# A change to a kernel

A Trainium2 kernel in raw Bass. Each change is traced through the code before it is run; then its result is given, and at the end why.

## The inputs

From the reference program:

~~~python
D_MODEL = 1024
BATCH = 1
SEQ = 512
DEPTH = 1
PLE_DIM = 256
SGU_WIDTH = D_MODEL
SGU_CHUNK = 128
SGU_GROUPS = 8
SGU_GROUP_WIDTH = SGU_WIDTH // SGU_GROUPS
V_DIM = 128
MLA_HEADS = D_MODEL // V_DIM
QK_NOPE = 128
QK_ROPE = 64
QK_DIM = QK_NOPE + QK_ROPE
Q_LORA = 384
KV_LORA = 256
ROPE_THETA = 10000.0
Q_BLOCK = 128
N_EXPERTS = 64
N_GROUPS = 8
EXPERTS_PER_GROUP = N_EXPERTS // N_GROUPS
TOPK_GROUPS = 4
TOP_K = 8
EXPERT_FF = 256
SHARED_FF = 256
ROUTED_SCALE = 2.5
NORM_EPS = 1e-6
LN_EPS = 1e-5
NEG_INF = -1e30
kernel_name = 'hybrid_sgu_mla_moe_block'
_drawn_inputs = setup_inputs
def setup_inputs(seed: int = 0) -> dict:
    key = jax.random.key(seed)
    ks = iter(jax.random.split(key, 48))
    f32 = jnp.float32
    L = DEPTH
    def nrm(shape, fan_in):
        return jax.random.normal(next(ks), shape, f32) * (fan_in ** -0.5)
    def gain(shape):
        return 1.0 + 0.05 * jax.random.normal(next(ks), shape, f32)
    def small(shape, s):
        return s * jax.random.normal(next(ks), shape, f32)
    in_width = sum(_in_sizes())
    x = jax.random.normal(next(ks), (BATCH, SEQ, D_MODEL), f32)
    p = jax.random.normal(next(ks), (L, BATCH, SEQ, PLE_DIM), f32)
    offsets = jax.random.randint(next(ks), (BATCH, 1), 0, 4096, dtype=jnp.int32)
    positions = offsets + jnp.arange(SEQ, dtype=jnp.int32)[None, :]
    return {
        'x': x,
        'p': p,
        'positions': positions,
        'g_mix': gain((L, D_MODEL)),
        'w_in': nrm((L, D_MODEL, in_width), D_MODEL),
        'sgu_ln_g': gain((L, SGU_WIDTH)),
        'sgu_ln_b': small((L, SGU_WIDTH), 0.02),
        'sgu_w': nrm((L, SGU_GROUPS, SGU_CHUNK, SGU_CHUNK), SGU_CHUNK),
        'sgu_b': small((L, SGU_GROUPS, SGU_CHUNK), 0.02),
        'mla_g_qa': gain((L, Q_LORA)),
        'mla_w_qb': nrm((L, Q_LORA, MLA_HEADS * QK_DIM), Q_LORA),
        'mla_g_kva': gain((L, KV_LORA)),
        'mla_w_kvb': nrm((L, KV_LORA, MLA_HEADS * (QK_NOPE + V_DIM)), KV_LORA),
        'qk_g_q_nope': gain((L, QK_NOPE)),
        'qk_g_k_nope': gain((L, QK_NOPE)),
        'qk_g_q_rope': gain((L, QK_ROPE)),
        'qk_g_k_rope': gain((L, QK_ROPE)),
        'w_o': nrm((L, D_MODEL, D_MODEL), D_MODEL),
        'g_ffn': gain((L, D_MODEL)),
        'w_router': nrm((L, D_MODEL, N_EXPERTS), D_MODEL),
        'b_router': small((L, N_EXPERTS), 0.01),
        'w_exp_gate': nrm((L, N_EXPERTS, D_MODEL, EXPERT_FF), D_MODEL),
        'w_exp_up': nrm((L, N_EXPERTS, D_MODEL, EXPERT_FF), D_MODEL),
        'w_exp_down': nrm((L, N_EXPERTS, EXPERT_FF, D_MODEL), EXPERT_FF),
        'w_sh_gate': nrm((L, D_MODEL, SHARED_FF), D_MODEL),
        'w_sh_up': nrm((L, D_MODEL, SHARED_FF), D_MODEL),
        'w_sh_down': nrm((L, SHARED_FF, D_MODEL), SHARED_FF),
        'g_ple_in': gain((L, D_MODEL)),
        'w_ple_gate': nrm((L, D_MODEL, D_MODEL), D_MODEL),
        'w_ple_proj': nrm((L, PLE_DIM, D_MODEL), PLE_DIM),
        'g_ple_out': gain((L, D_MODEL)),
    }
def setup_inputs(seed=0):
    import zlib
    import numpy as np
    out = dict(_drawn_inputs(seed))
    spreads = {}
    factors = {'qk_g_q_rope': 2.764, 'g_ple_in': 8.0, 'g_ple_out': 2.88}
    for name, (base, spread) in spreads.items():
        noise = np.random.default_rng([zlib.crc32(name.encode()), seed]).standard_normal(out[name].shape)
        drawn = base * np.exp(spread * noise) if base else spread * noise
        out[name] = jnp.asarray(drawn.astype(out[name].dtype))
    for name, factor in factors.items():
        out[name] = (out[name] * factor).astype(out[name].dtype)
    return out
~~~

## The kernel

This version passes the check below. Parts that the changes do not touch are left out, as marked.

~~~python
import concourse.bass as bass
from concourse import mybir
from contextlib import ExitStack
import numpy as np
def hybrid_block_kernel(nc, a, out):
    F32, F32R, BF16 = mybir.dt.float32, mybir.dt.float32r, mybir.dt.bfloat16
    I32, U32 = mybir.dt.int32, mybir.dt.uint32
    ALU, ACT, AX = mybir.AluOpType, mybir.ActivationFunctionType, mybir.AxisListType
    P = 128
    SEQ, D = a["x"].shape[1], a["x"].shape[2]
    NT, KD = SEQ // P, D // P
    PLE = a["p"].shape[3]
    G = a["sgu_w"].shape[1]
    QL, KVL = a["mla_w_qb"].shape[1], a["mla_w_kvb"].shape[1]
    NOPE, ROPE = a["qk_g_q_nope"].shape[1], a["qk_g_q_rope"].shape[1]
    H = a["mla_w_qb"].shape[2] // (NOPE + ROPE)
    QK, VD, HR = NOPE + ROPE, P, ROPE // 2
    E = a["w_router"].shape[2]
    FF = a["w_exp_gate"].shape[3]
# ... lines 20 to 25 left out
    KQ, KKV, KF = QL // P, KVL // P, FF // P
    OFF_U, OFF_V, OFF_LAT, OFF_GA, OFF_GB = 0, D, 2 * D, 2 * D + LAT, 3 * D + LAT
    NA = H * NT
    RING = 4
    WGU, WDN = KD * 2 * FF, KF * D
    WEXP = WGU + WDN
    NS = 104
    NPASS_MAX = -(-SEQ // NS)
# ... lines 34 to 38 left out
    with ctx:
        def sb(name, width, dt=F32):
            return ctx.enter_context(nc.sbuf_tensor(name, [P, width], dt))
        def sb2(name, width):
            with nc.sbuf_tensor(name + "_r", [P, width], F32R) as alias:
                pass
            t = sb(name, width)
            return t, alias
        def sem(name):
            return ctx.enter_context(nc.semaphore(name))
        def v2(t, at, x, y):
            return t[:, at:at + x * y].rearrange("p (x y) -> p x y", x=x)
# ... lines 51 to 53 left out
        x = v2(xr_, 0, NT, D)
        hT_, hT_r_ = sb2("hT", KD * SEQ)
        hT = v2(hT_, 0, KD, SEQ)
        V = v3(hT_, 0, NT, H, VD)
        hT_hi = v2(hT_r_, 0, KD, SEQ)
        win, win_r = sb2("win", 2 * 4096)
        ya_ = sb("ya", NT * D)
        ya = v2(ya_, 0, NT, D)
        xg = [ya_[:, i * D:(i + 1) * D] for i in range(2)]
        yo = [ya_[:, (2 + i) * D:(3 + i) * D] for i in range(2)]
        arena, arena_r = sb2("arena", RING * WEXP)
# ... lines 65 to 83 left out
        whi_r = v2(arena_r, o_kT, KD, 512)
# ... lines 85 to 109 left out
        h2s = [arena[:, z2 + (2 + i) * D:z2 + (3 + i) * D] for i in range(4)]
        wgu = [arena[:, r * WEXP:r * WEXP + WGU].rearrange("p (g k f) -> p k g f", g=2, k=KD)
               for r in range(RING)]
        wdn = [v2(arena, r * WEXP + WGU, KF, D) for r in range(RING)]
# ... lines 114 to 121 stand in the diff
        wo_hi = [[t_[:, o:o + 512] for t_, o in wo_at[c * KD:(c + 1) * KD]] for c in range(2)]
# ... lines 123 to 131 stand in the diff
        pbuf = v2(work, 0, NT, PLE)
        rt = [v3(work, 2 * D + i * 256, NT, 2, HR) for i in range(2)]
        qrot = [v3(work, i * 512, NT, 2, ROPE) for i in range(2)]
        kprot = v3(work, 512, NT, 2, ROPE)
# ... lines 136 to 139 left out
        ident, tri, ones = sb("ident", P), sb("tri", P), sb("ones", P)
# ... lines 141 to 152 left out
        sidx = [sb(f"sidx{i}", 1, U32) for i in range(2)]
        slots = [sm[:, 180 + 3 * i:183 + 3 * i] for i in range(4)]
        wt = [z[:, 2:3] for z in slots]
        rows = sb("rows", P)
        ROWS = [("positions", NT), ("g_mix", KD), ("g_ple_in", KD), ("sgu_b", G), ("mla_g_qa", KQ),
# ... lines 158 to 160 left out
        for name, n in ROWS:
            first = sum(len_ for _, len_ in ROWS[:len(col)])
# ... lines 163 to 167 left out
        addc = sm[:, 36:38]
# ... lines 169 to 192 left out
        bank = [ctx.enter_context(nc.psum_tensor(f"bank{i}", [P, 512], F32)) for i in range(8)]
# ... lines 194 to 197 left out
        win_ready = [sem(f"win_ready{i}") for i in range(2)]
# ... lines 199 to 219 left out
        sh_gu, sh_silu, sh_a, sh_at, sh_aT, sh_dn, sh_y = (sem(f"sh_{n}") for n in ("gu", "silu", "a", "at", "aT", "dn", "y"))
        held = sem("held")
        xg_zero = sem("xg_zero")
        w_gu = [sem(f"w_gu{r}") for r in range(RING)]
        w_dn = [sem(f"w_dn{r}") for r in range(RING)]
# ... lines 225 to 231 stand in the diff
        yt_ld = [sem(f"yt_loaded{n}") for n in range(2 * NT)]
        pn_ld, yt_add, yt_red = [sem(f"pn_loaded{t}") for t in range(NT)], sem("yt_add"), sem("yt_red")
# ... lines 234 to 243 left out
        assert T_H3 % 2 == 0 and T_H2 % 2 == 0
        P_SGU, P_Q, P_KV, P_WO, P_PLE = 40, 48, 64, 80, 88
        W_Q, W_KV, W_WO, W_SHDN, W_SHGU, W_GATE = 10, 14, 18, 20, 21, 22
        def chunk_width(w):
            return (QL, KVL + ROPE)[w] if w < 2 else 512
        def win_at(w):
            return (w % 2) * 4096
        def qkv_width(s):
            return KQ * 2 * QK if s < 4 else KKV * 512
        def qkv_chunk(t_, s, part):
            first = win_at(W_Q + s) + part * 2048
            return t_[:, first:first + qkv_width(s)]
        def last_P(w):
            if w < W_Q:
                return 4 * (w + 1)
            if w < W_KV:
                return P_Q + 4 * (w - W_Q + 1)
# ... lines 261 to 269 left out
        def at(b, q, per_expert, c):
            val = b * int(E * per_expert) + c if b is not None else c
            return val if q is None else q * int(RING * per_expert) + val
# ... lines 273 to 279 left out
        def _(sp):
            for t in range(NT):
                sp.dma_start(x[:, t, :], a["x"][0, t * P:(t + 1) * P, :]).then_inc(ld_x[t], 16)
            def free(w):
# ... lines 284 to 287 left out
            def chunk(w, dst, src):
                if w >= 2:
                    free(w - 2)
                sp.dma_start(dst, src).then_inc(win_ready[w % 2], 16)
            def small_loads():
# ... lines 293 to 297 left out
                sp.dma_start(lng, bc(a["sgu_ln_g"][0], D)).then_inc(ld_ln, 16)
                sp.dma_start(lnb, bc(a["sgu_ln_b"][0], D)).then_inc(ld_ln, 16)
            cols = [(OFF_LAT, QL), (OFF_LAT + QL, KVL + ROPE)]
            for off in (OFF_V, OFF_U, OFF_GA, OFF_GB):
                cols += [(off, 512), (off + 512, 512)]
            def small(dst, src):
                sp.dma_start(dst, src).then_inc(ld_small, 16)
            sp.dma_start(pos_i, a["positions"][0].rearrange("(t p) -> t p", p=P)).then_inc(ld_pos, 16)
            first = NT
            for name, n in ROWS[1:]:
                src = a[name][0] if name == "sgu_b" else a[name][0].rearrange("(k p) -> k p", p=P)
                sp.dma_start(rows[first:first + n, :], src).then_inc(ld_pos, 16)
                first += n
            for w, (off, n) in enumerate(cols):
                if w == 2:
                    small_loads()
                chunk(w, v2(win, win_at(w), KD, n),
                      w_in[:, off:off + n].rearrange("(k p) n -> p k n", p=P))
            for c in range(4):
                w = W_Q + c
                chunk(w, v2(win, win_at(w), KQ, 2 * QK),
                      a["mla_w_qb"][0][:, c * 2 * QK:(c + 1) * 2 * QK].rearrange("(k p) n -> p k n", p=P))
            for c in range(4):
                w = W_KV + c
                chunk(w, v2(win, win_at(w), KKV, 512),
                      a["mla_w_kvb"][0][:, c * 512:(c + 1) * 512].rearrange("(k p) n -> p k n", p=P))
            for c in range(2):
# ... lines 325 to 335 stand in the diff
            sp.wait_ge(ya_add, NA)
            sp.wait_ge(kp_rot, 1)
            sp.dma_start(gffn, bc(a["g_ffn"][0], D)).then_inc(ld_late, 16)
            sp.dma_start(gpo, bc(a["g_ple_out"][0], D)).then_inc(ld_late, 16)
            sp.dma_start(pbuf, a["p"][0, 0].rearrange("(t q) n -> q t n", q=P)).then_inc(ld_p, 16)
            sp.dma_start(wpj, a["w_ple_proj"][0].rearrange("(k p) n -> p k n", p=P)).then_inc(ld_pj, 16)
            free(W_SHGU - 2)
            for g, name in enumerate(("w_sh_gate", "w_sh_up")):
                at0 = win_at(W_SHGU) + g * KD * FF
                sp.dma_start(win[:, at0:at0 + KD * FF],
# ... lines 346 to 375 stand in the diff
                if t >= 2:
                    sp.wait_ge(yt_red, t - 1)
                rows_of_tile = y_dram[t * P * TOPK:(t + 1) * P * TOPK, :].rearrange("(q s) n -> q (s n)", q=P)
                for i in range(2):
                    half = slice(i * YT // 2, (i + 1) * YT // 2)
                    sp.dma_start(yt[t][:, half], rows_of_tile[:, half]).then_inc(yt_ld[2 * t + i], 16)
                if t == 1:
                    for i in range(2):
                        sp.wait_ge(gath[i], n_pass * (16 * E // 2) + 16)
                for u in ((), (0,), (1,), (2, 3))[t]:
                    sp.dma_start(ya[:, u, :], pn_dram[u * P:(u + 1) * P, :]).then_inc(pn_ld[u], 16)
# ... lines 387 to 393 left out
        def _(pool):
# ... lines 395 to 467 left out
            for n in range(NA):
                h, i = divmod(n, NT)
                pool.wait_ge(o_ready, n + 1)
                dst = ya[:, i, h * VD:(h + 1) * VD]
                pool.tensor_tensor(dst, dst, otmp[n % 2], ALU.add).then_inc(ya_add, 1)
                (c, k), low_part = divmod(n // 2, KD), n % 2
                if n == 0:
                    pool.wait_ge(tr_done, T_K)
                if k == 0 and not low_part:
                    pool.wait_ge(win_ready[c], win_count(W_WO + c))
                w_ = v2(win, win_at(c), KD, 512)[:, k, :]
                if not low_part:
                    pool.tensor_copy(wo_hi[c][k], w_).then_inc(wo_hi_r, 1)
                else:
                    pool.wait_ge(wo_hi_r, n // 2 + 1)
                    pool.tensor_tensor(v2(win_r, win_at(c), KD, 512)[:, k, :], w_, wo_hi[c][k].bitcast(F32),
                                       ALU.subtract).then_inc(wo_lo_r, 1)
            for t in range(NT):
                pool.wait_ge(ple_n, t + 1)
                pool.dma_start(pn_dram[t * P:(t + 1) * P, :], ya[:, t, :]).then_inc(pn_st, 16)
# ... lines 488 to 493 left out
            def gather_rows(j):
                pool.sem_inc(held, 1)
# ... lines 496 to 502 left out
            def gather(b, q, j):
                pool.wait_ge(idx_ready, at(b, q, 1, j + 1))
                if q is not None or j >= 2:
# ... lines 506 to 512 stand in the diff
                                        yo[j % 2][0:NS], None,
# ... lines 514 to 520 left out
            n_pass = pool.value_load(nb_i, min_val=1, max_val=NPASS_MAX)
# ... lines 522 to 532 left out
            for t in range(NT):
                z = yt[t]
                for i, pairs in enumerate((((2, 3), (2, 1)), ((6, 7),))):
                    pool.wait_ge(yt_ld[2 * t + i], 16)
                    for m, (to, from_) in enumerate(pairs):
                        dst = z[:, to * D:(to + 1) * D]
# ... lines 539 to 543 left out
        def _(act):
            def hT_evac(t):
                for T in (T_H + 2 * t, T_H + 2 * t + 1):
                    act.wait_ge(tr_done, T + 1)
                    act.activation(hT_hi[:, 4 * (T % 2):4 * (T % 2) + 4, t * P:(t + 1) * P],
                                   bank[4 + T % 2][:, :].rearrange("p (k q) -> p k q", k=4), ACT.Copy).then_inc(hT_hi_ready, 1)
            def split(w):
                n = chunk_width(w)
                act.wait_ge(win_ready[w % 2], win_count(w))
                for k in range(KD):
                    if w >= 1:
                        act.wait_ge(whi_used, KD * (w - 1) + k + 1)
                    act.activation(whi_r[:, k, 0:n], v2(win, win_at(w), KD, n)[:, k, :], ACT.Copy,
                                   scale=gmix[:, k:k + 1]).then_inc(hi_ready, 1)
            for t in range(NT):
                act.wait_ge(ld_x[t], 16)
                act.activation(hst[t], x[:, t, :], ACT.Square, accum_out=st[0][:, t:t + 1]).then_inc(rms_sq, 1)
                act.wait_ge(rms_ms, t + 1)
# ... lines 562 to 570 left out
            def evac(w, t):
                act.wait_ge(pj_done, 4 * w + t + 1)
                b_ = bank[t]
# ... lines 574 to 695 left out
            def ple_evac(n):
                t, half = divmod(n, 2)
                act.wait_ge(pj_done, P_PLE + n + 1)
                b_ = bank[(P_PLE + n) % 4]
# ... lines 700 to 722 left out
            for m in range(NT + 1):
                if m < NT:
# ... lines 725 to 727 left out
                    act.activation(sg, bank[2 + m % 2][:, 0:FF], ACT.Silu).then_inc(sh_silu, 1)
# ... lines 729 to 731 left out
                if m >= 1:
                    act.wait_ge(sh_at, m)
                    if m >= 3:
# ... lines 735 to 740 stand in the diff
            def step(b, q, j):
                free = q is None
                if not free or 1 <= j <= E:
                    n = j - 1
                    act.wait_ge(at_done, at(b, q, 1, n + 1))
                    if not free or n >= 2:
# ... lines 747 to 752 stand in the diff
                        act.wait_ge(a_ready, at(b, q, 1, j))
# ... lines 754 to 761 stand in the diff
                        act.wait_ge(dn_done, at(b, q, 1, j - 1))
                    for k in range(KF):
                        act.activation(wdn_hi[j % 2][:, k, :], wdn[j % RING][:, k, :], ACT.Copy).then_inc(dn_hi, 1)
# ... lines 765 to 773 stand in the diff
                with act.Fori(0, Q_LOOP) as q:
                    for j in range(5, 5 + RING):
# ... lines 776 to 779 left out
                    act.wait_ge(scat[i], at(b, None, 8, 16 * E // 2))
# ... lines 781 to 787 stand in the diff
                for half in range(2):
# ... lines 789 to 809 left out
        def _(dve):
# ... lines 811 to 821 left out
            def h_evac(t):
                for half in range(2):
# ... lines 824 to 826 left out
                    for k0, k1, lo in hT_lo:
                        if k0 // 4 == half:
                            last = dve.tensor_tensor(lo[:, :, q], half_T(T)[:, k0 % 4:k0 % 4 + k1 - k0, :],
                                                     hT_hi[:, k0:k1, q].bitcast(F32), ALU.subtract)
                    last.then_inc(tr_free[T % 2], 1)
            def split(w):
                n = chunk_width(w)
                for k in range(KD):
                    dve.wait_ge(hi_ready, KD * w + k + 1)
                    dve.scalar_tensor_tensor(v2(win_r, win_at(w), KD, n)[:, k, :], v2(win, win_at(w), KD, n)[:, k, :],
                                             gmix[:, k:k + 1], whi_r[:, k, 0:n].bitcast(F32), ALU.mult, ALU.subtract).then_inc(lo_ready, 1)
            for t in range(NT):
                dve.wait_ge(rms_sq, t + 1)
                mean(st[1][:, t:t + 1], st[0][:, t:t + 1], D, EPS).then_inc(rms_ms, 1)
                dve.wait_ge(rms_rt, t + 1)
                link(dve.reciprocal(st[3][:, t:t + 1], st[2][:, t:t + 1]))
                dve.tensor_scalar(hst[t], x[:, t, :], st[3][:, t:t + 1], None, ALU.mult).then_inc(rms_x, 1)
# ... lines 844 to 981 left out
            for t in range(NT):
                for c in range(2):
                    n = P_WO + 2 * t + c
                    dve.wait_ge(pj_done, n + 1)
                    dst = x[:, t, c * 512:(c + 1) * 512]
# ... lines 987 to 997 left out
                dve.scalar_tensor_tensor(h2s[t].rearrange("q (k p) -> q p k", k=KD), by_block(x[:, t, :]),
                                         st[3][:, t:t + 1], by_block(gffn), ALU.mult, ALU.mult).then_inc(h2_n, 1)
            h2T_evac(NT - 1)
            def sh_hidden(m):
                dve.wait_ge(sh_silu, m + 1)
                if m >= 2:
# ... lines 1004 to 1015 stand in the diff
            link(last)
            dve.wait_ge(const_pool, 3)
            dve.wait_ge(rt_score, 1)
            link(dve.tensor_tensor(rt_sel, rt_sc, rep(brt[:, :], [P, NT, E], 1), ALU.add))
# ... lines 1020 to 1049 left out
            for i in range(3):
                part = Rv[:, :, :, 6 + i].rearrange("p e t -> p t e")
# ... lines 1052 to 1118 left out
            n_pass = dve.value_load(nb_i, min_val=1, max_val=NPASS_MAX)
# ... lines 1120 to 1125 left out
            def step(b, q, j):
                free = q is None
                if not free or j + 3 < E:
                    select(b, q, j + 3)
                if not free or 1 <= j <= E:
                    n = j - 1
# ... lines 1132 to 1137 stand in the diff
                        dve.wait_ge(at_done, at(b, q, 1, j - 1))
# ... lines 1139 to 1146 stand in the diff
                        dve.tensor_tensor(wdn_lo[j % RING][:, k, :], wdn[j % RING][:, k, :],
# ... lines 1148 to 1158 stand in the diff
                    if not free or n >= 4:
                        dve.wait_ge(yB, at(b, q, 1, n - 3))
                    tokens_of(n, at(b, q, 1, n + 1))
            with dve.Fori(0, n_pass) as b:
# ... lines 1163 to 1173 left out
            def gated(t):
                dve.wait_ge(pn_ld[t], 16)
                for half in range(2):
                    dve.wait_ge(g_sig, 2 * t + half + 1)
                    sl = slice(half * 512, (half + 1) * 512)
                    link(dve.tensor_tensor(gt[:, sl], gt[:, sl], ya[:, t, sl], ALU.mult))
                    dve.tensor_tensor(x[:, t, sl], x[:, t, sl], gt[:, sl], ALU.add).then_inc(g_x, 1)
# ... lines 1181 to 1187 stand in the diff
                return dve.tensor_tensor(x[:, t, :], x[:, t, :], yt[t][:, n * D:(n + 1) * D], ALU.add)
            def h3_low(t):
                for half in range(2):
# ... lines 1191 to 1193 left out
                    dve.tensor_tensor(h3T[1][t % 2][:, ks, :], half_T(T), h3T[0][t % 2][:, ks, :].bitcast(F32),
                                      ALU.subtract).then_inc(tr_free[T % 2], 1)
# ... lines 1196 to 1218 left out
        def _(pe):
# ... lines 1220 to 1236 left out
            for t in range(NT):
                pe.wait_ge(rms_x, t + 1)
                for half in range(2):
                    transposes(T_H + 2 * t + half, blocks(hst[t], half))
                if t == 0:
                    pe.wait_ge(rows_ready, 1)
                    pe.transpose(bank[7][:, 0:NROW], rows[0:NROW, :], ident[0:NROW, 0:NROW]).then_inc(cols_done, 1)
            def z_chunk(slot, width, free, before):
                lo = v2(win_r, win_at(slot), KD, width)
                for t in range(NT):
                    if free is None:
                        for i in range(2):
                            pe.wait_ge(tr_free[i], t + 1)
                    else:
                        pe.wait_ge(pj_free[t], free)
                    for k in range(KD):
                        if t == 0:
                            pe.wait_ge(lo_ready, before + k + 1)
                        x_hi = hT_hi[:, k, tok(t)]
                        x_lo = [lo_[:, k - k0, tok(t)] for k0, k1, lo_ in hT_lo if k0 <= k < k1][0]
                        w_hi, w_lo = whi_r[:, k, 0:width], lo[:, k, :]
                        b_ = bank[t][:, 0:width]
# ... lines 1259 to 1311 left out
            for s in range(NA + 2):
                if s < NA:
# ... lines 1314 to 1317 left out
                    b_ = bank[s % 2]
# ... lines 1319 to 1349 left out
            def logits(t):
# ... lines 1351 to 1354 left out
                                     start=(k == 0), stop=(k == KD - 1))
                return last
            merged_T(0)
            merged_T(1)
            wo_lo = [v2(win_r, win_at(c), KD, 512) for c in range(2)]
            pe.wait_ge(o_ready, NA)
            for t in range(NT):
                for i in range(2):
                    pe.wait_ge(tr_free[i], T_M // 2 + t + 1)
                for c in range(2):
# ... lines 1365 to 1367 left out
                    for k in range(KD):
                        hi, lo = mT[0][t % 2][:, k, :], mT[1][t % 2][:, k, :]
# ... lines 1370 to 1391 left out
                                    for k in range(PLE // P)], 512).then_inc(pj_done, 1)
            for i in range(4):
                pe.wait_ge(pj_free[i], P_PLE // 4 + 2)
            pe.wait_ge(win_ready[1], win_count(W_SHGU))
            shgu = win[:, win_at(1):win_at(1) + WGU].rearrange("p (g k f) -> p k g f", g=2, k=KD)
            shdn = v2(win, win_at(0), KF, D)
            def gate_up(bk, xT, w):
                for k in range(KD):
                    last = pe.matmul(bk[:, :], xT[:, k, :], w[:, k], start=(k == 0), stop=(k == KD - 1))
# ... lines 1401 to 1407 stand in the diff
                    for k in range(KF):
                        last = pe.matmul(bank[6 + half][:, :], aT_buf[:, k, :], w[:, k, half * 512:(half + 1) * 512],
                                         start=(k == 0), stop=(k == KF - 1))
# ... lines 1411 to 1470 left out
            n_pass = pe.value_load(nb_i, min_val=1, max_val=NPASS_MAX)
            def step(b, q, j):
                free = q is None
                if not free or 1 <= j <= E:
                    n = j - 1
                    pe.wait_ge(a_ready, at(b, q, 1, n + 1))
                    if not free or n >= 1:
                        pe.wait_ge(at_ready, at(b, q, 1, n))
                    hidden_T(a_[n % 2]).then_inc(at_done, 1)
# ... lines 1480 to 1489 stand in the diff
                    if not free or n >= 1:
                        pe.wait_ge(idx_ready, at(b, q, 1, n))
                    for t in range(NT):
                        r_ = Rv[:, n, t, :] if free else Rv[:, bass.ds(q * RING + n, 1), t, :].rearrange("p o c -> p (o c)")
                        last = pe.matmul(bank[5][:, 0:9], S_[n % 2][:, t, :], r_, start=(t == 0), stop=(t == NT - 1))
                    last.then_inc(tab_done, 1)
                if not free or 0 <= j + 1 < E:
                    n = j + 1
                    pe.wait_ge(gath[n % 2], at(b, q, 8, 16 * (n // 2 + 1)))
                    if not free or n >= 1:
                        pe.wait_ge(xta, at(b, q, 1, n))
                        pe.wait_ge(xtb, at(b, q, 1, n))
# ... lines 1502 to 1504 left out
                    last.then_inc(xt_done, 1)
                if not free or 1 <= j <= E:
                    n = j - 1
# ... lines 1508 to 1515 stand in the diff
                            hi, lo = aT_hi[n % 2][:, k, :], aT_lo[n % 2][:, k, :]
                            w_hi = wdn_hi[n % 2][:, k, cols]
                            b_ = bank[6 + half][:, :]
# ... lines 1519 to 1521 left out
                    last.then_inc(dn_done, 1)
# ... lines 1523 to 1539 left out
            for t in range(NT):
                for i in range(2):
                    pe.wait_ge(tr_free[i], T_H3 // 2 + t + 1)
                for half in range(2):
# ... lines 1544 to 1550 stand in the diff
                        hi, lo = h3T[0][t % 2][:, k, :], h3T[1][t % 2][:, k, :]
                        b_ = bank[2 * (t % 2) + half][:, :]
                        pe.matmul(b_, hi, g_hi[half][:, k, :], start=(k == 0), stop=False)
# ... lines 1554 to 1575 left out
~~~

## The check

Each version is built for the chip and then run in the instruction-level simulator with its race detector on. The run must end, and the outputs must be finite and agree with the reference within bounds. A version can fail by a data race, a semaphore race, a deadlock, NaN or inf, wrong values, a read of memory that it has not written, or a refusal by the build. The simulator fills memory that was never written with NaN and refuses most reads of bytes that still belong to an earlier tile. The race detector takes semaphore waits and drains, with what follows from them, as order. Queue order serves between TensorE's matmuls and transposes, except in the row-tile case below; on another engine it does not order a compute instruction's write after an earlier compute instruction's read, whatever the distance. It also counts as data races, when nothing orders them, two engines on one PSUM bank and 32-partition quadrant, reads included; two matmuls from different row tiles of one tiling mode into one bank and quadrant; and two Pool instructions in which different Q7 cores both read or both write the same 16 partitions, the cores being counted from each operand's start partition. A wait on an engine's compute instruction covers its earlier compute instructions. Most reads of SBUF or PSUM bytes last written under another tensor's name are refused, padding included.

## Change 1, to the kernel above

~~~diff
--- before.py
+++ after.py
@@ -114,8 +114,17 @@
         wdn_lo = [v2(arena_r, r * WEXP + WGU, KF, D) for r in range(RING)]
         wdn_hi = [v2(hT_r_, i * WDN, KF, D) for i in range(2)]
         YT = TOPK * D
-        yt = [arena[:, (t % 2) * YT:(t % 2 + 1) * YT] for t in range(NT)]
-        g_hi = [v2(arena_r, 2 * YT + c * 4096, KD, 512) for c in range(2)]
+        yt = [arena[:, (1 + t % 2) * YT:(2 + t % 2) * YT] for t in range(NT)]
+        g_raw = [v2(arena, c * 4096, KD, 512) for c in range(2)]
+        g_lo = [v2(arena_r, c * 4096, KD, 512) for c in range(2)]
+        g_hi = [v2(win_r, c * 4096, KD, 512) for c in range(2)]
+        KS = 6
+        NPR = KS // 2
+        gu_w = [v2(arena, r * WEXP, 2, KD * FF) for r in range(RING)]
+        gu_lo = [v2(arena_r, r * WEXP, 2, KD * FF) for r in range(RING)]
+        gu_hi = [v2(win_r, i * 2 * KS * FF, 2, KS * FF) for i in range(2)]
+        x_lo = v2(win_r, 4 * KS * FF, KS, P)
+        assert 4 * KS * FF + KS * P <= 2 * 4096
         h3T = [[v2(hT_r_, (2 * part + i) * D, KD, P) for i in range(2)] for part in range(2)]
         work, work_r = sb2("work", 3328)
         wo_at = [(arena_r, 3 * WEXP + i * 512) for i in range(WEXP // 512)] + [(work_r, D + i * 512) for i in range(4)]
@@ -123,9 +132,9 @@
         S_all = work[:, 0:SEQ].bitcast(BF16)
         S_ = [S_all[:, i * SEQ:(i + 1) * SEQ].rearrange("p (t q) -> p t q", t=NT)
               for i in range(2)]
-        xgT = v2(work, D, KD, P)
+        x_hi, x_f = v2(work_r, D, 6, P), v2(work, D + 6 * P, KD - 6, P)
         sg = work[:, 2 * D:2 * D + FF]
-        a_ = [v2(work, 2 * D + FF * (1 + i), KF, P) for i in range(2)]
+        a_ = [work[:, 2 * D + FF * (1 + i):2 * D + FF * (2 + i)] for i in range(2)]
         aT = [v2(work, 2 * D + FF * (3 + i), KF, P) for i in range(2)]
         aT_hi = [v2(work_r, 2 * D + FF * (3 + i), KF, P) for i in range(2)]
         aT_lo = [v2(work_r, SEQ + FF * i, KF, P) for i in range(2)]
@@ -225,7 +234,8 @@
         sel_ready, tab_done, tab_sum, idx_ready = sem("sel_ready"), sem("tab_done"), sem("tab_sum"), sem("idx_ready")
         gath = [sem(f"gathered{i}") for i in range(2)]
         scat = [sem(f"scattered{i}") for i in range(2)]
-        xt_done, xta, xtb = sem("xt_done"), sem("xt_evac_a"), sem("xt_evac_b")
+        xt_done, xt_hi, xta, xtb = sem("xt_done"), sem("xt_hi"), sem("xt_evac_a"), sem("xt_evac_b")
+        gu_hi_r, gu_lo_r, gate_room = sem("gate_up_hi_ready"), sem("gate_up_lo_ready"), sem("gate_room")
         gu_done, silu_done, a_ready, at_done, at_hi, at_ready = sem("gu_done"), sem("silu_done"), sem("a_ready"), sem("at_done"), sem("at_hi"), sem("at_ready")
         dn_hi, dn_lo = sem("down_hi_ready"), sem("down_lo_ready")
         dn_done, yA, yB = sem("dn_done"), sem("y_evac_a"), sem("y_evac_b")
@@ -325,11 +335,12 @@
                 w = W_WO + c
                 chunk(w, v2(win, win_at(w), KD, 512),
                       a["w_o"][0][:, c * 512:(c + 1) * 512].rearrange("(k p) n -> p k n", p=P))
-            def expert(e, r, one=True):
+            def expert_gu(e, r, one=True):
                 for g, name in enumerate(("w_exp_gate", "w_exp_up")):
                     src = a[name][0][e] if one else a[name][0][bass.ds(e, 1)].rearrange("o d f -> (o d) f")
                     sp.dma_start(arena[:, r * WEXP + g * KD * FF:r * WEXP + (g + 1) * KD * FF],
                                  src.rearrange("(p k) f -> p (k f)", p=P)).then_inc(w_gu[r], 16)
+            def expert_dn(e, r, one=True):
                 src = a["w_exp_down"][0][e] if one else a["w_exp_down"][0][bass.ds(e, 1)].rearrange("o d f -> (o d) f")
                 sp.dma_start(arena[:, r * WEXP + WGU:(r + 1) * WEXP],
                              src.rearrange("(p k) f -> p (k f)", p=P)).then_inc(w_dn[r], 16)
@@ -346,30 +357,39 @@
                              a[name][0].rearrange("(p k) f -> p (k f)", p=P)).then_inc(win_ready[1], 16)
             chunk(W_SHDN, win[:, win_at(W_SHDN):win_at(W_SHDN) + WDN],
                   a["w_sh_down"][0].rearrange("(p k) f -> p (k f)", p=P))
-            expert(1, 1)
+            expert_gu(1, 1)
+            expert_dn(1, 1)
             for i in range(4):
                 sp.wait_ge(pj_free[i], P_PLE // 4 + 2)
-            expert(0, 0)
-            expert(3, 3)
+            expert_gu(0, 0)
+            expert_dn(0, 0)
+            expert_gu(3, 3)
+            expert_dn(3, 3)
             sp.wait_ge(h2_st, 16 * NT)
             sp.wait_ge(tr_done, T_MT)
             sp.wait_ge(ple_n, NT)
-            expert(2, 2)
-            for c in range(2):
-                chunk(W_GATE + c, v2(win, win_at(W_GATE + c), KD, 512),
-                      a["w_ple_gate"][0][:, c * 512:(c + 1) * 512].rearrange("(k p) n -> p k n", p=P))
+            expert_gu(2, 2)
+            expert_dn(2, 2)
             with sp.Fori(1, E // RING) as q:
                 for r in range(RING):
+                    sp.wait_ge(gu_done, q * RING + (r - RING + 1))
+                    expert_gu(q * RING + r, r, one=False)
                     sp.wait_ge(dn_done, q * RING + (r - RING + 1))
-                    expert(q * RING + r, r, one=False)
+                    expert_dn(q * RING + r, r, one=False)
             sp.wait_ge(nb_ready, 1)
             n_pass = sp.value_load(nb_i, min_val=1, max_val=NPASS_MAX)
             with sp.If(n_pass > 1):
                 with sp.Fori(1, n_pass) as b:
                     with sp.Fori(0, E // RING) as q:
                         for r in range(RING):
+                            sp.wait_ge(gu_done, b * E + q * RING + (r - RING + 1))
+                            expert_gu(q * RING + r, r, one=False)
                             sp.wait_ge(dn_done, b * E + q * RING + (r - RING + 1))
-                            expert(q * RING + r, r, one=False)
+                            expert_dn(q * RING + r, r, one=False)
+            sp.wait_ge(gate_room, n_pass)
+            for c in range(2):
+                sp.dma_start(g_raw[c], a["w_ple_gate"][0][:, c * 512:(c + 1) * 512].rearrange(
+                    "(k p) n -> p k n", p=P)).then_inc(win_ready[c], 16)
             for i in range(2):
                 sp.wait_ge(scat[i], n_pass * (16 * E // 2))
             for t in range(NT):
@@ -506,7 +526,7 @@
                     pool.wait_ge(xt_done, at(b, q, 1, j - 1))
                 gather_rows(j)
             def scatter(b, q, j):
-                pool.wait_ge(yA, at(b, q, 1, j + 1))
+                pool.wait_ge(yA, at(b, q, 2, 2 * (j + 1)))
                 pool.wait_ge(yB, at(b, q, 1, j + 1))
                 pool.sem_inc(held, 1)
                 pool.indirect_dma_start(y_dram, bass.IndirectOffsetOnAxis(sidx[j % 2][0:NS, 0:1], 0),
@@ -735,6 +755,7 @@
                         act.wait_ge(sh_dn, m - 2)
                     act.activation(aT[(m - 1) % 2], bank[4][:, 0:FF].rearrange("p (k q) -> p k q", k=KF),
                                    ACT.Copy).then_inc(sh_aT, 1)
+            act.wait_ge(sh_dn, NT)
             act.wait_ge(pn_st, 16 * NT)
             act.wait_ge(nb_ready, 1)
             n_pass = act.value_load(nb_i, min_val=1, max_val=NPASS_MAX)
@@ -747,6 +768,14 @@
                         act.wait_ge(dn_done, at(b, q, 1, n - 1))
                     act.activation(aT_hi[n % 2], bank[4][:, 0:FF].rearrange("p (k q) -> p k q", k=KF),
                                    ACT.Copy).then_inc(at_hi, 1)
+                if not free or 0 <= j + 1 < E:
+                    n = j + 1
+                    act.wait_ge(w_gu[n % RING], at(b, q, 8, 32 * (n // RING + 1)))
+                    if not free or n >= 2:
+                        act.wait_ge(gu_done, at(b, q, 1, n - 1))
+                    for i in range(NPR):
+                        cols = slice(2 * FF * i, 2 * FF * (i + 1))
+                        act.activation(gu_hi[n % 2][:, :, cols], gu_w[n % RING][:, :, cols], ACT.Copy).then_inc(gu_hi_r, 1)
                 if not free or 0 <= j < E:
                     act.wait_ge(gu_done, at(b, q, 1, j + 1))
                     if not free or j >= 1:
@@ -754,8 +783,12 @@
                     act.activation(sg, bank[2 + j % 2][:, 0:FF], ACT.Silu).then_inc(silu_done, 1)
                 if not free or 0 <= j + 1 < E:
                     act.wait_ge(xt_done, at(b, q, 1, j + 2))
-                    act.activation(xgT[:, 0:4, :], bank[0][:, :].rearrange("p (k q) -> p k q", k=4),
+                    act.activation(x_hi[:, 0:4, :], bank[0][:, :].rearrange("p (k q) -> p k q", k=4),
+                                   ACT.Copy).then_inc(xt_hi, 1)
+                    act.activation(x_f, bank[1][:, (KS - 4) * P:512].rearrange("p (k q) -> p k q", k=KD - KS),
                                    ACT.Copy).then_inc(xta, 1)
+                    act.activation(x_hi[:, 4:KS, :], bank[1][:, 0:(KS - 4) * P].rearrange("p (k q) -> p k q", k=KS - 4),
+                                   ACT.Copy).then_inc(xt_hi, 1)
                 if not free or 0 <= j < E:
                     act.wait_ge(w_dn[j % RING], at(b, q, 4, 16 * (j // RING + 1)))
                     if not free or j >= 2:
@@ -765,9 +798,13 @@
                 if not free or 1 <= j <= E:
                     n = j - 1
                     act.wait_ge(dn_done, at(b, q, 1, n + 1))
+                    if free and n == E - 4:
+                        act.wait_ge(gu_done, at(b, q, 1, n + 2))
+                        act.sem_inc(gate_room, 1)
                     if not free or n >= 2:
                         act.wait_ge(scat[n % 2], at(b, q, 8, 16 * (n // 2)))
                     act.activation(yo[n % 2][:, 0:512], bank[6][:, :], ACT.Copy).then_inc(yA, 1)
+                    act.activation(yo[n % 2][:, 512:1024], bank[7][:, :], ACT.Copy).then_inc(yA, 1)
             with act.Fori(0, n_pass) as b:
                 for j in range(-1, 5):
                     step(b, None, j)
@@ -781,7 +818,7 @@
             for c in range(2):
                 act.wait_ge(win_ready[c], win_count(W_GATE + c))
                 for k in range(KD):
-                    act.activation(g_hi[c][:, k, :], v2(win, win_at(c), KD, 512)[:, k, :], ACT.Copy,
+                    act.activation(g_hi[c][:, k, :], g_raw[c][:, k, :], ACT.Copy,
                                    scale=gple[:, k:k + 1]).then_inc(g_hi_r, 1)
             def gate(t):
                 act.wait_ge(f_inv, t + 1)
@@ -1004,12 +1041,10 @@
                     dve.wait_ge(sh_at, m - 1)
                 hidden(m, None).then_inc(sh_a, 1)
             def hidden(j, w):
-                dst = a_[j % 2].rearrange("q k p -> q p k")
-                up = bank[2 + j % 2][:, FF:2 * FF].rearrange("q (p k) -> q p k", k=KF)
-                s_ = sg.rearrange("q (p k) -> q p k", k=KF)
+                up = bank[2 + j % 2][:, FF:2 * FF]
                 if w is None:
-                    return dve.tensor_tensor(dst, s_, up, ALU.mult)
-                return dve.scalar_tensor_tensor(dst, s_, w, up, ALU.mult, ALU.mult)
+                    return dve.tensor_tensor(a_[j % 2], sg, up, ALU.mult)
+                return dve.scalar_tensor_tensor(a_[j % 2], sg, w, up, ALU.mult, ALU.mult)
             link(dve.memset(low, 0.0))
             for g in range(1, NG):
                 last = dve.memset(low[:, g, 0:g], 1.0)
@@ -1132,6 +1167,13 @@
                     dve.wait_ge(at_hi, at(b, q, 1, n + 1))
                     dve.tensor_tensor(aT_lo[n % 2], bank[4][:, 0:FF].rearrange("p (k q) -> p k q", k=KF),
                                       aT_hi[n % 2].bitcast(F32), ALU.subtract).then_inc(at_ready, 1)
+                if not free or 0 <= j + 1 < E:
+                    n = j + 1
+                    for i in range(NPR):
+                        cols = slice(2 * FF * i, 2 * FF * (i + 1))
+                        dve.wait_ge(gu_hi_r, at(b, q, NPR, NPR * n + i + 1))
+                        dve.tensor_tensor(gu_w[n % RING][:, :, cols].bitcast(F32R), gu_w[n % RING][:, :, cols],
+                                          gu_hi[n % 2][:, :, cols].bitcast(F32), ALU.subtract).then_inc(gu_lo_r, 1)
                 if not free or 0 <= j < E:
                     dve.wait_ge(silu_done, at(b, q, 1, j + 1))
                     if not free or j >= 2:
@@ -1139,8 +1181,12 @@
                     dve.wait_ge(idx_ready, at(b, q, 1, j + 1))
                     hidden(j, wt[j % 4]).then_inc(a_ready, 1)
                 if not free or 0 <= j + 1 < E:
-                    dve.wait_ge(xt_done, at(b, q, 1, j + 2))
-                    dve.tensor_copy(xgT[:, 4:8, :], bank[1][:, :].rearrange("p (k q) -> p k q", k=4)).then_inc(xtb, 1)
+                    dve.wait_ge(xt_hi, at(b, q, 2, 2 * (j + 1) + 1))
+                    dve.tensor_tensor(x_lo[:, 0:4, :], bank[0][:, :].rearrange("p (k q) -> p k q", k=4),
+                                      x_hi[:, 0:4, :].bitcast(F32), ALU.subtract)
+                    dve.wait_ge(xt_hi, at(b, q, 2, 2 * (j + 1) + 2))
+                    dve.tensor_tensor(x_lo[:, 4:KS, :], bank[1][:, 0:(KS - 4) * P].rearrange("p (k q) -> p k q", k=KS - 4),
+                                      x_hi[:, 4:KS, :].bitcast(F32), ALU.subtract).then_inc(xtb, 1)
                 if not free or 0 <= j < E:
                     for k in range(KF):
                         dve.wait_ge(dn_hi, at(b, q, KF, KF * j + k + 1))
@@ -1148,11 +1194,9 @@
                                           wdn_hi[j % 2][:, k, :].bitcast(F32), ALU.subtract).then_inc(dn_lo, 1)
                 if not free or 1 <= j <= E:
                     n = j - 1
-                    dve.wait_ge(dn_done, at(b, q, 1, n + 1))
                     if not free or n >= 2:
                         dve.wait_ge(scat[n % 2], at(b, q, 8, 16 * (n // 2)))
-                    dve.tensor_tensor(sidx[n % 2][:, :], slots[n % 4][:, 1:2], addc[:, 1:2], ALU.add)
-                    dve.tensor_copy(yo[n % 2][:, 512:1024], bank[7][:, :]).then_inc(yB, 1)
+                    dve.tensor_tensor(sidx[n % 2][:, :], slots[n % 4][:, 1:2], addc[:, 1:2], ALU.add).then_inc(yB, 1)
                 if not free or j + 3 < E:
                     n = j + 3
                     dve.wait_ge(tab_done, at(b, q, 1, n + 1))
@@ -1181,7 +1225,7 @@
             def gate_low(c, ks):
                 for k in ks:
                     dve.wait_ge(g_hi_r, KD * c + k + 1)
-                    dve.scalar_tensor_tensor(v2(win_r, win_at(c), KD, 512)[:, k, :], v2(win, win_at(c), KD, 512)[:, k, :],
+                    dve.scalar_tensor_tensor(g_raw[c][:, k, :].bitcast(F32R), g_raw[c][:, k, :],
                                              gple[:, k:k + 1], g_hi[c][:, k, :].bitcast(F32), ALU.mult, ALU.subtract).then_inc(g_lo_r, 1)
             gate_low(0, range(KD))
             def add_row(t, n):
@@ -1401,7 +1445,8 @@
                 return last
             def hidden_T(a_buf):
                 for k in range(KF):
-                    last = pe.transpose(bank[4][:, k * P:(k + 1) * P], a_buf[:, k, :], ident[:, :])
+                    last = pe.transpose(bank[4][:, k * P:(k + 1) * P], a_buf.rearrange("q (p k) -> q k p", k=KF)[:, k, :],
+                                        ident[:, :])
                 return last
             def down(aT_buf, w):
                 for half in range(2):
@@ -1480,10 +1525,23 @@
                 if not free or 0 <= j < E:
                     pe.wait_ge(w_gu[j % RING], at(b, q, 8, 32 * (j // RING + 1)))
                     pe.wait_ge(xta, at(b, q, 1, j + 1))
-                    pe.wait_ge(xtb, at(b, q, 1, j + 1))
                     if not free or j >= 2:
                         pe.wait_ge(a_ready, at(b, q, 1, j - 1))
-                    gate_up(bank[2 + j % 2], xgT, wgu[j % RING]).then_inc(gu_done, 1)
+                    b_ = bank[2 + j % 2][:, :]
+                    for k in range(KS, KD):
+                        pe.matmul(b_, x_f[:, k - KS, :], wgu[j % RING][:, k], start=(k == KS), stop=False)
+                    pe.wait_ge(xt_hi, at(b, q, 2, 2 * j + 2))
+                    pe.wait_ge(xtb, at(b, q, 1, j + 1))
+                    for k in range(KS):
+                        if k % 2 == 0:
+                            pe.wait_ge(gu_hi_r, at(b, q, NPR, NPR * j + k // 2 + 1))
+                            pe.wait_ge(gu_lo_r, at(b, q, NPR, NPR * j + k // 2 + 1))
+                        w_hi = gu_hi[j % 2][:, :, k * FF:(k + 1) * FF]
+                        pe.matmul(b_, x_hi[:, k, :], w_hi, start=False, stop=False)
+                        pe.matmul(b_, x_lo[:, k, :], w_hi, start=False, stop=False)
+                        last = pe.matmul(b_, x_hi[:, k, :], gu_lo[j % RING][:, :, k * FF:(k + 1) * FF],
+                                         start=False, stop=(k == KS - 1))
+                    last.then_inc(gu_done, 1)
                 if not free or j + 3 < E:
                     n = j + 3
                     pe.wait_ge(sel_ready, at(b, q, 1, n + 1))
@@ -1508,8 +1566,7 @@
                     pe.wait_ge(at_ready, at(b, q, 1, n + 1))
                     pe.wait_ge(dn_lo, at(b, q, KF, KF * (n + 1)))
                     if not free or n >= 1:
-                        pe.wait_ge(yA, at(b, q, 1, n))
-                        pe.wait_ge(yB, at(b, q, 1, n))
+                        pe.wait_ge(yA, at(b, q, 2, 2 * n))
                     for half in range(2):
                         cols = slice(half * 512, (half + 1) * 512)
                         for k in range(KF):
@@ -1544,7 +1601,7 @@
                     w = W_GATE + half
                     if t >= 2:
                         pe.wait_ge(g_sig, 2 * (t - 2) + half + 1)
-                    w_lo = v2(win_r, win_at(w), KD, 512)
+                    w_lo = g_lo[half]
                     for k in range(KD):
                         if t == 0:
                             pe.wait_ge(g_lo_r, KD * half + k + 1)
~~~

### Trace

1. Diff, hunk by hunk.
   - Views: `yt` moves up by one `YT`. `g_raw`/`g_lo` view arena/arena_r 0..8191, `g_hi` moves to `win_r`. New are `gu_w` (arena), `gu_lo` (arena_r), `gu_hi` and `x_lo` (`win_r`).
   - `xgT` splits into `x_hi` (work_r) and `x_f` (work). `a_` becomes flat.
   - New semaphores: `xt_hi`, `gu_hi_r`, `gu_lo_r`, `gate_room`.
   - SP: `expert` splits in two; the gate weights load after the expert loop behind `gate_room`.
   - Pool: scatter waits `yA` at two per expert.
   - ACT: waits `sh_dn`; adds the `gu_hi` split, `x_hi`/`x_f` evacuations, `gate_room` and the second half of `yo`; reads `g_raw`.
   - DVE: flat `hidden`; the low gate/up parts, `x_lo`, `sidx` without `dn_done`; `gate_low` on `g_raw`.
   - PE: strided `a_buf` transposes, the mixed gate/up group, `yA` only before down, `w_lo = g_lo[half]`.

2. Sizes. WGU = 4096, WDN = 2048, WEXP = 6144, arena 24576 floats. `yt` covers 8192..24575 and `g_raw` 0..8191, so both fit. `gu_hi[1]` ends at 6144, `x_lo` spans 6144..6911, under 8192. `x_hi` takes D..D+767 and `x_f` D+768..D+1023, the old `xgT` bytes.

3. Does anything still use `win` when `gu_hi` starts? At j = -1 ACT writes `gu_hi[0]` over the shared expert's weights. The new `act.wait_ge(sh_dn, NT)` stands before it, and the shared downs follow their gate/up work on PE. `x_lo` is written by DVE after `xt_hi`, which ACT raises later still. Ordered.

4. Ring reuse. `expert_gu` for q=1, r=0 waits `gu_done` >= 1, so expert 0's gate/up is finished before slot 0's 0..4095 is overwritten. ACT's and DVE's reads precede that through `gu_hi_r` and `gu_lo_r`, which PE awaited. The down part still waits `dn_done` >= 1. For the last, q=15, r=3, the values are 60 and 60. `w_gu` counts 32 per expert on each slot, matching `32 * (n // RING + 1)`. No cycle appears: loading expert 4 needs only expert 0's results.

5. x evacuation. For j=-1, `xt_hi` reaches 1 after bank 0 is read; DVE waits 1 and then reads bank 0 while ACT reads bank 1. DVE waits 2 before bank 1, after both ACT reads there. Thus no two engines share a bank. PE's next transposes wait `xta` and `xtb`; `xtb` also covers the first DVE subtraction because a wait on an engine's compute instruction covers its earlier compute instructions. Overwriting `x_hi` for j+2 follows ACT's `gu_done` wait in the same step. Closed.

6. `gate_room`. With n = 60, ACT has `dn_done` >= 61 and `gu_done` >= 62. That frees slot 0 wholly and slot 1's gate/up bytes 6144..10239; `g_raw` reaches only 8191. Each pass adds one if step j = 61 is in the unrolled tail; the value of `Q_LOOP` is on a line left out. The printed `select(b, q, j + 3)` limit is consistent with a tail beginning at 61. No deadlock follows from printed lines.

7. y evacuation. ACT alone reads banks 6 and 7, raising `yA` twice; PE waits `2 * n`, Pool `2 * (j + 1)`. DVE's `sidx` write waits the scatter two back. It no longer needs `dn_done`, since it reads no bank. `tokens_of` waits `yB` at n-3 with n = j+3, hence after the read of the slot being reused. Closed.

8. Operands of `hidden_T`: `a_buf.rearrange("q (p k) -> q k p")` picks columns p*2+k, the same permutation formerly made by `hidden`'s destination. The down weights' "(p k)" row order is matched.

9. PSUM group: k = 6, 7 first with `start=(k == KS)`, then 18 products for k 0..5, `stop` at the last. One start in bank 2 or 3. On trn2 the Trainium skill's PSUM page says the first matmul clears the bank's bits and later ones add, so the group sums correctly.

10. Who writes the bytes PE reads, and under which name? `gu_hi`, `x_hi` and `x_lo` are written and read under `win_r`, `work_r`, `win_r`. `x_f` is written and read under `work`. `wgu` for k 6, 7 is written by SP's DMA to `arena` and read under `arena`. These agree.

11. The low gate/up part: DVE's destination is `gu_w[n % RING][:, :, cols].bitcast(F32R)`, and `gu_w` is `v2(arena, ...)`. PE's operand is `gu_lo[j % RING][:, :, k * FF:(k + 1) * FF]`, and `gu_lo` is `v2(arena_r, ...)`. `sb2` makes `name + "_r"` and `name` two separate tensors at one address. Does `bitcast` move the write to the alias? `hT_hi[...].bitcast(F32)` reads bytes that ACT wrote through `hT_r_`, so a bitcast there must keep its tensor's name, or that read would be refused. The write therefore stands under `arena`.

12. Does any other instruction write these bytes under `arena_r` before PE's read? For j=0, slot 0 bytes 0..1535 and 2048..3583: SP's DMA writes `arena`, then DVE writes `arena`. The `arena_r` writers printed are `wdn_lo` (4096..6143 of a slot) and earlier phases (`whi_r`, `wo_hi`), all overwritten later by the DMA. None writes there afterwards. By contrast `wdn_lo` is written and read through `arena_r`. The check refuses most reads of bytes last written under another tensor's name, so the third matmul of k = 0 for expert 0 likely meets it.

13. The gate repeats the pattern: `gate_low` writes `g_raw[c][:, k, :].bitcast(F32R)` under `arena`, and PE reads `g_lo[half]` under `arena_r`. It is met much later.

14. Weighing: orders, counts and sizes close on printed lines. The name mismatch in step 11 lies on every schedule, at the first expert's low product. The forecast is a refused read there, ahead of any output comparison. The remaining doubt is whether the check treats the bitcast write as the alias.

Verdict before the run: it reads memory that it has not written, or goes out of bounds (chance of passing: 15 in 100).

### Result

The version read memory that it had not written, or went out of bounds.

~~~text
RuntimeError: Attempt to read data for sbuf tensor arena_r (id: 12) accessed memory that's potentially conflicting with
  - arena (line 41, 
~~~

## Trying a fix

Steps 11 and 12 found it: the refused `arena_r` (id 12) read is the `gu_lo` operand, whose conflicting `arena` (line 41; the message is cut there) write is DVE's bitcast. The destination must carry the alias's name; step 13's `gate_low` needs the same.

~~~diff
--- before.py
+++ after.py
@@ -1173,5 +1173,5 @@
                         cols = slice(2 * FF * i, 2 * FF * (i + 1))
                         dve.wait_ge(gu_hi_r, at(b, q, NPR, NPR * n + i + 1))
-                        dve.tensor_tensor(gu_w[n % RING][:, :, cols].bitcast(F32R), gu_w[n % RING][:, :, cols],
+                        dve.tensor_tensor(gu_lo[n % RING][:, :, cols], gu_w[n % RING][:, :, cols],
                                           gu_hi[n % 2][:, :, cols].bitcast(F32), ALU.subtract).then_inc(gu_lo_r, 1)
                 if not free or 0 <= j < E:
@@ -1226,5 +1226,5 @@
                 for k in ks:
                     dve.wait_ge(g_hi_r, KD * c + k + 1)
-                    dve.scalar_tensor_tensor(g_raw[c][:, k, :].bitcast(F32R), g_raw[c][:, k, :],
+                    dve.scalar_tensor_tensor(g_lo[c][:, k, :], g_raw[c][:, k, :],
                                              gple[:, k:k + 1], g_hi[c][:, k, :].bitcast(F32), ALU.mult, ALU.subtract).then_inc(g_lo_r, 1)
             gate_low(0, range(KD))
~~~

Both low parts are now written and read under `arena_r` at the same addresses and type, as `wdn_lo` already is; counts and space are unchanged. Columns for k = 6 and 7 stay under `arena`. The new risk is that each strided operand spans bytes of the other name between its two halves, should the check take whole spans. The left-out `Q_LOOP` could also hide a `gate_room` deadlock. A pass is favoured. Chance of passing: 77 in 100.

The patched version was refused by the build.

~~~text
DOES NOT COMPILE: (TensorTensor: I-3034)Source Kernel "kernel:"File "kernel.py",line 1175 [INTERNAL_ERROR] [NCC_IBIR228] State buffer allocation failed: total size of tensors that need to be allocated in state buffer to execute I-3034 exceeds state buffer per-partition capacity.
Total accessed bytes per partition: 229384
Tensor details:
arena: 98304 Bytes per Partition and total of: 12582912 Bytes in SB
win_r: 32768 Bytes per Partition and total of: 4194304 Bytes in SB
arena_r: 98304 Bytes per Partition and total of: 12582912 Bytes in SB
SB partition size: 229376
[cut]
~~~

### A second try, on top of the first

The first cause stands, but its patch fell short: the low product's destination became a second full-width view, and the build refused line 1175. That subtraction now names `arena`, 98304 bytes, `arena_r`, 98304, and `win_r`, 32768, together 229376, the partition's capacity. The stated total is 229384; the cut message does not explain the further 8. Tensors at one address are counted separately. `gate_low` names the same three plus `gple`. A repair needs a narrower float32r name at arena's start. The last `gu_lo` slot ends at 3 * 6144 + 4096 = 22528 floats, and `g_lo` at 8192, so an alias without the last WDN floats serves both: 90112 + 98304 + 32768 = 221184. A single narrower `win_r` for both chunks would not do, because `g_hi` fills it.

~~~diff
--- before.py
+++ after.py
@@ -62,4 +62,6 @@
         xg = [ya_[:, i * D:(i + 1) * D] for i in range(2)]
         yo = [ya_[:, (2 + i) * D:(3 + i) * D] for i in range(2)]
+        with nc.sbuf_tensor("arena_g", [P, RING * WEXP - WDN], F32R) as arena_g:
+            pass
         arena, arena_r = sb2("arena", RING * WEXP)
         base = 0
@@ -117,10 +119,10 @@
         yt = [arena[:, (1 + t % 2) * YT:(2 + t % 2) * YT] for t in range(NT)]
         g_raw = [v2(arena, c * 4096, KD, 512) for c in range(2)]
-        g_lo = [v2(arena_r, c * 4096, KD, 512) for c in range(2)]
+        g_lo = [v2(arena_g, c * 4096, KD, 512) for c in range(2)]
         g_hi = [v2(win_r, c * 4096, KD, 512) for c in range(2)]
         KS = 6
         NPR = KS // 2
         gu_w = [v2(arena, r * WEXP, 2, KD * FF) for r in range(RING)]
-        gu_lo = [v2(arena_r, r * WEXP, 2, KD * FF) for r in range(RING)]
+        gu_lo = [v2(arena_g, r * WEXP, 2, KD * FF) for r in range(RING)]
         gu_hi = [v2(win_r, i * 2 * KS * FF, 2, KS * FF) for i in range(2)]
         x_lo = v2(win_r, 4 * KS * FF, KS, P)
~~~

The alias is made and released as in `sb2`, so it starts where `arena` does and takes no lasting space. Each subtraction now totals 221184 bytes, leaving 8192 for `gple` and the unexplained 8. DVE writes and PE reads the low parts under `arena_g`. Remaining risks are strided reads judged by whole span and the left-out `Q_LOOP` tail behind `gate_room`. Nothing printed makes either likely. Chance of passing: 80 in 100.

The patched version passed the check.

The run confirms that one name for the low parts and a narrower alias satisfy the check; the patched version was not run on a chip. Each patched store keeps its address, type and order, so the patch only quiets the check and gives up no overlap. No run tested the `gate_low` hunk alone. The second try's "low product's destination" is that of DVE's subtraction, as its next sentences have it. Its "A repair needs" is too strong: the run shows that the narrower alias suffices, not that it is the only repair. The width behind `gple` stands on lines left out; that the build accepted the version shows that it fits. Try 1's "space are unchanged" holds for storage, not for the build's count per instruction.

## Why change 1 failed

The deciding rule is in the check: most reads of bytes last written under another tensor's name are refused, PE's matmul read of `gu_lo` here among them. Before the change the names matched: `gate_low` wrote `v2(win_r, ...)`, and PE read `win_r`.

The first try showed a second rule, from the build: the tensors that one instruction names count at full width, even where they share an address.

By the code a chip would read the ordered, correct bytes; only the checker objects (not run).

The trace in hindsight. Step 11 decided it, with step 12. The result settles the doubt left in step 14, whether a bitcast counts as the alias: it does not. Step 13's second instance was in the failing version and not reached; in the patched version `gate_low` writes `g_lo`, under the name that PE reads. Step 2's sizes are offsets inside the tensors and did not touch the build's sum per instruction.

Step 5 is false in "Overwriting `x_hi` for j+2": step j evacuates expert j+1, and j+2 is the `xt_done` count. Its ordering conclusion holds, since `gu_done` at j+1 means that expert j's gate/up products, which read `x_hi`, are finished.

Step 6 rested on the left-out `Q_LOOP`. No printed line settles it, but the patched version's run ended. Steps 6 and 12 say bytes where their offsets count floats; nothing turns on it.

To carry over. Where two tensors share bytes under two names, follow each new view to its base tensor and check that the last write before a read uses the same base; a `bitcast` on the destination does not move the write to the alias. Before naming an alias in an instruction, add up the full widths of all the SBUF tensors that it names, since the build counts aliases separately.
